# A change to a kernel

A Trainium2 kernel in raw Bass. Each change is traced through the code before it is run; then its result is given, and at the end why.

## The inputs

From the reference program:

~~~python
D_MODEL = 1024
BATCH = 1
SEQ = 256
DEPTH = 2
CHUNK = 64
HEAD_DIM = 64
ATTN_WIDTH = D_MODEL // 2
RWKV_WIDTH = D_MODEL - ATTN_WIDTH
N_Q_HEADS = ATTN_WIDTH // HEAD_DIM
N_KV_HEADS = 2
GQA_GROUP = N_Q_HEADS // N_KV_HEADS
KV_WIDTH = N_KV_HEADS * HEAD_DIM
WINDOW = 128
WINDOW_CHUNKS = WINDOW // CHUNK
N_RWKV_HEADS = RWKV_WIDTH // HEAD_DIM
DECAY_LORA = max(32, int(round(1.8 * D_MODEL ** 0.5 / 32)) * 32)
AAA_LORA = max(32, int(round(1.8 * D_MODEL ** 0.5 / 32)) * 32)
GATE_LORA = max(32, int(round(0.6 * D_MODEL ** 0.8 / 32)) * 32)
RWKV_LNX_EPS = 64e-5
PEER_HEADS = 8
PEER_TOPK = 16
N_SUBKEYS = 128
N_EXPERTS = N_SUBKEYS * N_SUBKEYS
PEER_HALF = 128
PEER_TOKEN_BLOCK = 128
PLE_DIM = 256
NORM_EPS = 1e-6
NEG_INF = -1e30
OFF_Q = 0
OFF_K = OFF_Q + ATTN_WIDTH
OFF_V = OFF_K + KV_WIDTH
OFF_RWKV = OFF_V + KV_WIDTH
RWKV_IN = 3 * RWKV_WIDTH + DECAY_LORA + AAA_LORA + GATE_LORA
IN_WIDTH = OFF_RWKV + RWKV_IN
kernel_name = "hybrid_swa_rwkv7_peer_block"
~~~

## The kernel

This version passes the check below. Parts that the changes do not touch are left out, as marked.

~~~python
from contextlib import ExitStack
import numpy as np
import concourse.bass as bass
from concourse import mybir
F32 = mybir.dt.float32
F32R = mybir.dt.float32r
BF16 = mybir.dt.bfloat16
U32 = mybir.dt.uint32
ALU = mybir.AluOpType
ACT = mybir.ActivationFunctionType
AX = mybir.AxisListType
P = 128
DEPTH, SEQ, D = 2, 256, 1024
TB = SEQ // P
KT = D // P
CHUNK, HD, NH, NKV = 64, 64, 8, 2
NCHUNK = SEQ // CHUNK
EPS, LNX_EPS = 1e-6, 64e-5
# ... lines 19 to 22 left out
PH, TOPK, NSUB = 8, 16, 128
# ... lines 24 to 37 left out
C_GMIX, C_GFFN, C_GPLE, C_BIN, C_MU = 0, 8, 16, 24, 45
# ... lines 39 to 49 left out
def projection_tile(layer, stage, k):
    slab, first = {"in": (S_IN, 0), "out": (S_OUT, IN_TILES), "wq": (S_WQ, IN_TILES + KT), "ple": (S_GATE, N_PRE)}[stage]
    peer = stage == "ple"
    return Tile(layer, slab + k // 2, k % 2, layer * N_ALL + first + k + 2 * NSUB * peer, layer * DVE_ALL + first + k + NSUB * peer)
def hybrid_encoder(nc, x, w_slabs, peer_slabs, vecs, consts, p_t, g_final, out):
    with ExitStack() as ctx:
        def sem(name):
            return ctx.enter_context(nc.semaphore(name))
# ... lines 58 to 60 left out
        xres = place("xres", 0, [TB, D])
        hTh = place("hTh", 2048, [KT, SEQ], F32R)
        hTl = place("hTl", 4096, [KT, SEQ], F32R)
# ... lines 64 to 68 left out
        stat = place("stat", 19168, [256])
        M = 19424
        high = place("high", M, [DEEP, D], F32R)
        low = place("low", M + DEEP * D, [DEEP, D], F32R)
        R = M + 8192
        zeros = place("zeros", R + 25088, [P])
        praw = place("praw", R + 24064, [DEPTH, 2, SEQ])
        xn = place("xn", R, [TB, D])
        gfin = place("gfin", R + 6144, [D])
        obuf = place("obuf", R + 8192, [TB, D])
# ... lines 79 to 89 left out
        rnorm = place("rnorm", M + 7168, [4, SEQ])
# ... lines 91 to 93 left out
        X = place("X", M + 4096, [TB * NH, P])
# ... lines 95 to 99 left out
        yc = place("yc", R + 2048, [TB, 512])
        ysq = place("ysq", R + 3072, [TB, 512])
# ... lines 102 to 132 left out
        sc = place("sc", R + 12288, [TB, HC, NSUB])
# ... lines 134 to 144 left out
        sgm = place("sgm", R + 2048, [TB, D])
        ptmp = place("ptmp", R + 4096, [TB, D])
        PS = ctx.enter_context(nc.psum_tensor("PS", [P, 8, 512], F32))
        ident = cst[:, K_ID:K_ID + P]
        ones2 = cst[:, K_ONES:K_ONES + P]
        iota = cst[:, K_IOTA:K_IOTA + NSUB]
        iota16 = cst[:, K_IOTA16:K_IOTA16 + TOPK]
        ssq, rstd = stat[:, 0:2], stat[:, 2:4]
        amax, anm, arow, asink, aden = (stat[:, 8 + 16 * i:24 + 16 * i] for i in range(5))
        gmean, gvar = stat[:, 96:112], stat[:, 112:128]
        assq, arstd = stat[:, 128:130], stat[:, 130:132]
# ... lines 156 to 167 stand in the diff
        pT_ps, pT_ready, pv_ps, ao_ready, ao_ssq, ao_ms, ao_rms, ao_normed, aoT_ps, yTa_hi, yTa_ready = (
            sem(n) for n in ("pT_ps", "pT_ready", "pv_ps", "ao_ready", "ao_ssq", "ao_ms", "ao_rms", "ao_normed", "aoT_ps", "yTa_hi", "yTa_ready"))
        lora_in, lora_ps, gates_ready, g_ready = (sem(n) for n in ("lora_in", "lora_ps", "gates_ready", "g_ready"))
        sqk_ready, kss_ps, kss_max, knorm, csum_ready, decay_ready = (
            sem(n) for n in ("sqk_ready", "kss_ps", "kss_max", "knorm", "csum_ready", "decay_ready"))
        rk_ready, bonus_ps, bonus_ready, bkt_ready, tok_ps, tok_ready = (
            sem(n) for n in ("rk_ready", "bonus_ps", "bonus_ready", "bkt_ready", "tok_ps", "tok_ready"))
        prod_ps, prod_ready, mt_ready, m_ps, xm_ready, px_ready, xp_ps, xpt_ps = (
            sem(n) for n in ("prod_ps", "prod_ready", "mt_ready", "m_ps", "xm_ready", "px_ready", "xp_ps", "xpt_ps"))
        rhs_ps, rhs_ready, sa_ps, sa_ready, y_ps, y_ready, st_ps, st_ready = (
            sem(n) for n in ("rhs_ps", "rhs_ready", "sa_ps", "sa_ready", "y_ps", "y_ready", "st_ps", "st_ready"))
        yc_ready, ysq_ready, yv_ready, ystd, yn_ready, yT_ps, yg_ready, yTr_hi, yTr_ready = (
            sem(n) for n in ("yc_ready", "ysq_ready", "yv_ready", "ystd", "yn_ready", "yT_ps", "yg_ready", "yTr_hi", "yTr_ready"))
        q_ready, psc_ps, psc_ready = (sem(n) for n in ("q_ready", "psc_ps", "psc_ready"))
        bd_ready, bexp_ready, slot_ready, slot_ps, slot_T = (sem(n) for n in ("bd_ready", "bexp_ready", "slot_ready", "slot_ps", "slot_T"))
        is_i2_made, hots_made, spread_ps, gated = (sem(n) for n in ("is_i2_made", "hots_made", "spread_ps", "gated"))
        ga_ready, w_hi, w_lo, peer_ps = (sem(n) for n in ("ga_ready", "w_hi", "w_lo", "peer_ps"))
        sgm_ready, ple_sum = (sem(n) for n in ("sgm_ready", "ple_sum"))
        out_ready, out_done = sem("out_ready"), sem("out_done")
        dve_step, act_step, pool_step = sem("dve_step"), sem("act_step"), sem("pool_step")
        block = ctx.enter_context(nc.Block())
        def raw(slab, part):
            return ring[:, slab % RING, part * D:(part + 1) * D]
        c0 = [N_ALL * L + N_PRE for L in range(DEPTH)]
# ... lines 192 to 198 stand in the diff
                sp.dma_start(ring[:, n % RING, :], src).then_inc(filled[n % RING], 16)
            def wait_free(L, n):
                before, Lb = (n - RING, L) if n >= RING else (S_GATE + n if n else S_PLE, L - 1)
                if Lb < 0:
                    return
                if before == S_LORA:
                    sp.wait_ge(lora_ps, 3 * (Lb + 1))
                elif before < S_LORA:
                    sp.wait_ge(low_dve, projection_tile(Lb, "in", min(2 * before + 1, IN_TILES - 1)).low + 1)
                elif before < S_WQ:
                    sp.wait_ge(low_dve, projection_tile(Lb, "out", 2 * (before - S_OUT) + 1).low + 1)
                elif before < S_PEER:
                    sp.wait_ge(low_dve, projection_tile(Lb, "wq", 2 * (before - S_WQ) + 1).low + 1)
                elif before >= S_GATE:
                    sp.wait_ge(low_dve, projection_tile(Lb, "ple", 2 * (before - S_GATE) + 1).low + 1)
                else:
                    sp.wait_ge(low_dve, v0[L] + NSUB - 2 * (S_GATE - 1 - before))
            for L in range(DEPTH):
                for n in range(S_PEER + RING):
                    wait_free(L, n)
                    load(L, n, w_slabs[L, n] if n < S_PEER else peer_slabs[L, n - S_PEER])
                    if L == 0 and n == RING - 1:
                        sp.dma_start(praw[:], p_t).then_inc(in_p, 16)
                with sp.Fori(0, (S_UV - S_PEER) // RING) as i:
                    for j in range(RING):
                        sp.wait_ge(low_pool, NSUB * L + 2 * (RING * i + j) + 2)
                        load(L, j, peer_slabs[L, RING * i + (j + RING)])
                with sp.Fori(0, (S_VV - S_UV) // RING) as i:
                    for j in range(RING):
                        sp.wait_ge(low_dve, v0[L] + RING * i + (j + 1))
                        load(L, j, peer_slabs[L, RING * i + (j + S_UV - S_PEER + RING)])
                with sp.Fori(0, (S_GATE - S_VV) // RING - 1) as i:
                    for j in range(RING):
                        sp.wait_ge(low_dve, v0[L] + HELD + 2 * (RING * i + j) + 2)
                        load(L, j, peer_slabs[L, RING * i + (j + S_VV - S_PEER + RING)])
# ... lines 234 to 249 stand in the diff
                        pool.wait_ge(m_ps, 4 * LEVELS * L + 4 * (lv - 1))
# ... lines 251 to 256 stand in the diff
                    pool.tensor_tensor(low[:, b], ring[:, place, half * D:(half + 1) * D], high[:, b].bitcast(F32), ALU.subtract).then_inc(low_pool, 1)
                with pool.Fori(0, HELD // 8) as i:
                    for j in range(8):
                        split_u(8 * i + j, j % 2, j // 2 % RING, c0[L] + 8 * i + j, j)
# ... lines 261 to 266 stand in the diff
            def link(ins):
                steps[0] += 1
                ins.then_inc(act_step, 1)
                act.wait_ge(act_step, steps[0])
            def split(tile):
                if tile.count >= DEEP:
# ... lines 273 to 297 stand in the diff
                for m in range(IN_TILES):
                    tile = projection_tile(L, "in", m)
                    act.wait_ge(part_used, tile.count + 1)
                    src = PS[:, 4 + m % 4, 0:SEQ]
                    if m < RW_TILES:
                        act.activation(fpad[:, m, 1:SEQ + 1], src, ACT.Identity, bias=V[:, C_BIN + m:C_BIN + m + 1]).then_inc(in_evac, 1)
                    elif m < T_K:
                        if m == T_Q:
                            act.wait_ge(bq_ready, L + 1)
                        act.activation(aT[:, m - T_Q], src, ACT.Identity, bias=bq8[:, m - T_Q:m - T_Q + 1], scale=HD ** -0.5).then_inc(in_evac, 1)
                    else:
                        act.activation(aT[:, m - T_Q], src, ACT.Identity, bias=V[:, C_BIN + m:C_BIN + m + 1]).then_inc(in_evac, 1)
                    if m + 4 < IN_TILES:
                        split(projection_tile(L, "in", m + 4))
                act.wait_ge(vtA_ps, L + 1)
                act.copy(vtA[:], PS[:, 0, 0:TB * P]).then_inc(vtA_ready, 1)
                for tb in range(TB):
                    act.wait_ge(nm_ready, TB * L + tb + 1)
                    lg = lg1 if tb else lg0
                    for h in range(NH):
                        c = tb * NH + h
                        act.activation(lg[:, h], lg[:, h], ACT.Exp, bias=anm[:, c:c + 1], accum_out=arow[:, c:c + 1])
                    act.activation(asink[:, tb * NH:(tb + 1) * NH], asink[:, tb * NH:(tb + 1) * NH], ACT.Exp).then_inc(p_ready, 1)
# ... lines 321 to 323 left out
                        act.copy(PT0[:, 4 * n:4 * n + 4], PS[:, 1 + n].rearrange("p (a b) -> p a b", a=4)).then_inc(pT_ready, 1)
                    else:
                        act.copy(PT1[:, 2 * (n - 2):2 * (n - 1)], PS[:, 2 + n].rearrange("p (a c b) -> p a c b", a=2, c=2)).then_inc(pT_ready, 1)
# ... lines 327 to 334 stand in the diff
                act.wait_ge(mixed, L + 1)
                act.activation(xw_t[0:64], fm[0:64, T_LORA], ACT.Tanh).then_inc(lora_in, 1)
                act.activation(xg_s[:, :, :], fm[:, T_GATE:T_GATE + 2], ACT.Sigmoid).then_inc(lora_in, 1)
                act.wait_ge(lora_ps, 3 * L + 1)
                act.wait_ge(yTa_ready, L + 1)
                for t in range(4):
                    ins = act.activation(sw[:, t], PS[:, t // 2, (t % 2) * SEQ:(t % 2 + 1) * SEQ], ACT.Sigmoid, bias=V[:, C_W0 + t:C_W0 + t + 1])
                ins.then_inc(gates_ready, 1)
                act.wait_ge(lora_ps, 3 * L + 2)
                for t in range(4):
                    ins = act.activation(avec[:, t], PS[:, 2 + t // 2, (t % 2) * SEQ:(t % 2 + 1) * SEQ], ACT.Sigmoid, bias=V[:, C_A0 + t:C_A0 + t + 1])
# ... lines 346 to 353 stand in the diff
                act.wait_ge(csum_ready, 2 * L + 2)
                act.activation(wprev[:], cprev[:], ACT.Exp, scale=-EXP_MINUS_HALF).then_inc(decay_ready, 1)
                for n, dst in enumerate((vtok, btok, ktok)):
                    act.wait_ge(tok_ps, 3 * L + n + 1)
                    act.copy(dst[:], PS[:, 2 * n:2 * n + 2]).then_inc(tok_ready, 1)
# ... lines 359 to 362 left out
                for c in range(NCHUNK):
                    o = 64 * (c % 2)
                    act.wait_ge(sa_ps, NCHUNK * L + c + 1)
                    act.copy(sa[o:o + 64], PS[o:o + 64, 1]).then_inc(sa_ready, 1)
# ... lines 367 to 375 stand in the diff
                act.copy(hTh[:, 4:8], ytmp[:]).then_inc(yTr_hi, 1)
                for k in range(4, KT):
# ... lines 378 to 384 stand in the diff
                    act.copy(qT[:, m], PS[:, 4 + m % 4, 0:SEQ]).then_inc(q_ready, 1)
                    if m + 4 < HC:
                        split(projection_tile(L, "wq", m + 4))
# ... lines 388 to 390 left out
                def split_tile(count, j, place, half, fill):
                    act.wait_ge(part_used, c0[L] + count - DEEP + 1)
                    act.wait_ge(filled[place], fill)
                    act.copy(high[:, (c0[L] + j) % DEEP], ring[:, place, half * D:(half + 1) * D]).then_inc(part_hi, 1)
# ... lines 395 to 398 left out
                def split_uv(i, j, v):
                    if v:
                        act.wait_ge(low_pool, NSUB * L + HELD + 1 + RING * i + j)
# ... lines 402 to 446 left out
                with act.Fori(0, HELD // RING - 1) as i:
                    for j in range(RING):
                        s = RING * i + j
                        act.wait_ge(w_lo, NSUB * L + 1 + s)
# ... lines 451 to 454 left out
                for s in range(HELD - RING, HELD):
                    act.wait_ge(w_lo, NSUB * L + 1 + s)
# ... lines 457 to 475 left out
                for lo, hi in ((0, QT // 8), (QT // 8, HELD // 8 - 1)):
                    with act.Fori(lo, hi) as i:
                        for j in range(8):
                            late(8 * i + j, i, j, lo == 0)
                for j in range(7):
# ... lines 481 to 493 stand in the diff
            def link(ins):
# ... lines 495 to 527 stand in the diff
                dve.tensor_scalar(bq8, V[:, C_BIN + T_Q:C_BIN + T_K], HD ** -0.5, None, ALU.mult).then_inc(bq_ready, 1)
                dve.memset(fpad[:, :, 0:1], 0.0).then_inc(dve_step, 1)
                steps[0] += 1
                dve.wait_ge(dve_step, steps[0])
                for m in range(RW_TILES):
                    split(projection_tile(L, "in", m + 4))
                    dve.wait_ge(in_evac, IN_TILES * L + m + 1)
                    link(dve.tensor_tensor(fm[:, m], fpad[:, m, 0:SEQ], fpad[:, m, 1:SEQ + 1], ALU.subtract))
                    ins = dve.scalar_tensor_tensor(fm[:, m], fm[:, m], V[:, C_MU + m:C_MU + m + 1], fpad[:, m, 1:SEQ + 1], ALU.mult, ALU.add)
                ins.then_inc(mixed, 1)
                for m in range(RW_TILES + 4, IN_TILES):
                    split(projection_tile(L, "in", m))
                sinks = V[:, C_SINK:C_SINK + NH]
                for tb in range(TB):
# ... lines 542 to 545 left out
                    for h in range(NH):
                        bank = 4 + h // 2 if tb else 1 + h // 4
                        at = (h % 2) * 2 * P if tb else (h % 4) * P
                        ins = dve.scalar_tensor_tensor(lg[:, h], dist, -SLOPES[h], PS[:, bank, at:at + nk], ALU.mult, ALU.add)
                    link(ins)
                    c = slice(tb * NH, (tb + 1) * NH)
                    link(dve.tensor_reduce(amax[:, c], lg[:], AX.X, ALU.max))
                    link(dve.tensor_tensor(amax[:, c], amax[:, c], sinks, ALU.max))
                    dve.tensor_scalar(anm[:, c], amax[:, c], -1.0, None, ALU.mult)
                    dve.tensor_tensor(asink[:, c], sinks, amax[:, c], ALU.subtract).then_inc(nm_ready, 1)
                for tb in range(TB):
                    c = slice(tb * NH, (tb + 1) * NH)
                    dve.wait_ge(p_ready, TB * L + tb + 1)
                    link(dve.tensor_tensor(aden[:, c], arow[:, c], asink[:, c], ALU.add))
                    link(dve.reciprocal(aden[:, c], aden[:, c]))
                    dve.wait_ge(pv_ps, TB * L + tb + 1)
                    dve.tensor_tensor(ao[:, tb].rearrange("p (h d) -> p h d", h=NH),
                                      PS[:, 0 if tb else 3].rearrange("p (h d) -> p h d", h=NH),
                                      bc(aden[:, c], HD), ALU.mult).then_inc(ao_ready, 1)
# ... lines 565 to 571 stand in the diff
                for k in range(4):
                    dve.wait_ge(yTa_hi, 4 * L + k // 2 * 2 + 2)
                    ins = dve.scalar_tensor_tensor(hTl[:, k], PS[:, 4 + k // 2, (k % 2) * SEQ:(k % 2 + 1) * SEQ], V[:, C_AN + k:C_AN + k + 1],
                                                   hTh[:, k].bitcast(F32), ALU.mult, ALU.subtract)
                ins.then_inc(yTa_ready, 1)
                for t in range(4):
                    ins = dve.tensor_scalar(kk[:, t], fm[:, 4 + t], V[:, C_KK + t:C_KK + t + 1], None, ALU.mult)
                link(ins)
                dve.tensor_tensor(sqk[:], kk[:], kk[:], ALU.mult).then_inc(sqk_ready, 1)
                dve.wait_ge(gates_ready, 2 * L + 1)
                for t in range(4):
                    ins = dve.tensor_tensor_scan(csum[:, t], cst[:, K_RESET:K_RESET + SEQ], sw[:, t], 0.0, ALU.mult, ALU.add)
# ... lines 584 to 587 left out
                dve.tensor_scalar(rnorm[:], PS[:, 6:8].rearrange("p a (b c) -> p (a b) c", b=2), 1e-24, None, ALU.max).then_inc(kss_max, 1)
                dve.wait_ge(gates_ready, 2 * L + 2)
                for t in range(4):
                    ins = dve.tensor_scalar(kmod[:, t], avec[:, t], 1.0, V[:, C_KA + t:C_KA + t + 1], ALU.subtract, ALU.mult)
                link(ins)
                link(dve.scalar_tensor_tensor(kmod[:], kmod[:], 1.0, fm[:, 4:8], ALU.add, ALU.mult))
                for t in range(4):
# ... lines 595 to 601 stand in the diff
                v8 = lambda t: t[:].rearrange("p a (b c) -> p (a b) c", b=TB)
                dve.tensor_tensor(bt[:], bvec[:], winv[:], ALU.mult)
                dve.tensor_tensor(kt[:], kmod[:], winv[:], ALU.mult).then_inc(bkt_ready, 1)
                arv = ar[:].rearrange("p a b c d -> p (a b) c d")
                dve.scalar_tensor_tensor(arv[:, :, 0], v8(kk), -1.0, v8(wprev), ALU.mult, ALU.mult)
                dve.tensor_tensor(arv[:, :, 1], fm[:, 0:4].rearrange("p a (b c) -> p (a b) c", b=TB), v8(wcum), ALU.mult).then_inc(bkt_ready, 1)
                dve.wait_ge(bonus_ps, L + 1)
                dve.tensor_tensor(bonus_v[:], PS[:, 6:8].rearrange("p a (b c) -> p (a b) c", b=2), fm[:, 8:12], ALU.mult).then_inc(bonus_ready, 1)
                pm = cst[:, K_PMASK:K_PMASK + 256].unsqueeze(1).broadcast_to([P, 2, 256])
                for n in range(16):
                    dve.wait_ge(prod_ps, 16 * L + n + 1)
                    dve.tensor_tensor(prods[:, n].rearrange("p (a b) -> p a b", a=2),
                                      PS[:, 6 + n % 2].rearrange("p (a b) -> p a b", a=2), pm, ALU.mult).then_inc(prod_ready, 1)
                for lv in range(LEVELS):
                    for g in range(4):
                        gs = slice(4 * g, 4 * g + 4)
                        four = lambda a: a.rearrange("p (a b) -> p a b", a=4)
                        if lv == 0:
                            dve.wait_ge(m_ps, 4 * LEVELS * L + g + 1)
                            dve.wait_ge(mt_ready, LEVELS * L + 1)
                            eye = ident.unsqueeze(1).broadcast_to([P, 4, P])
                            dve.tensor_tensor(XT[:, gs], Mt[:, 0, gs], eye, ALU.add)
                            dve.tensor_tensor(X[:, gs], four(PS[:, g]), eye, ALU.add).then_inc(xm_ready, 1)
# ... lines 625 to 627 left out
                        if lv < LEVELS - 1:
                            dve.tensor_tensor(XT[:, gs], XT[:, gs], four(PS[:, g]), ALU.add)
                            dve.tensor_tensor(X[:, gs], X[:, gs], four(PS[:, 4 + g]), ALU.add).then_inc(xm_ready, 1)
                        else:
                            dve.tensor_tensor(XT[:, gs], XT[:, gs], four(PS[:, g]), ALU.add).then_inc(xm_ready, 1)
# ... lines 633 to 635 left out
                for c in range(NCHUNK):
# ... lines 637 to 642 left out
                    for b in range(2):
                        hr = slice(64 * b, 64 * b + 64)
                        src = PS[hr, 3, 0:4 * HD].rearrange("p (a b) -> p a b", a=4)
                        wend = wcum[hr, :, 64 * c + 63:64 * c + 64].broadcast_to([64, 4, HD])
                        state = ST[hr, c % 2, :, hr]
                        if c:
                            link(dve.tensor_tensor(state, ST[hr, (c - 1) % 2, :, hr], src, ALU.add))
                            ins = dve.tensor_tensor(state, state, wend, ALU.mult)
                        else:
                            ins = dve.tensor_tensor(state, src, wend, ALU.mult)
                    ins.then_inc(st_ready, 1)
                dve.wait_ge(y_ready, NCHUNK * (L + 1))
                y16 = ytok[:].rearrange("p a (h d) -> p (a h) d", h=NH)
                yc16 = yc[:].rearrange("p a (h d) -> p (a h) d", h=NH)
                link(dve.tensor_reduce(gmean, y16, AX.X, ALU.add))
# ... lines 658 to 667 stand in the diff
                dve.wait_ge(yT_ps, L + 1)
                for t in range(4):
                    ins = dve.tensor_scalar(ytmp[:, t], PS[:, 4 + t // 2, (t % 2) * SEQ:(t % 2 + 1) * SEQ],
                                            V[:, C_LNW + t:C_LNW + t + 1], V[:, C_LNB + t:C_LNB + t + 1], ALU.mult, ALU.add)
                link(ins)
                link(dve.tensor_tensor(ytmp[:], ytmp[:], bonus_v[:], ALU.add))
                dve.wait_ge(g_ready, L + 1)
                dve.tensor_tensor(ytmp[:], ytmp[:], gT[:], ALU.mult).then_inc(yg_ready, 1)
                dve.wait_ge(yTr_hi, L + 1)
                dve.tensor_tensor(hTl[:, 4:8], ytmp[:], hTh[:, 4:8].bitcast(F32), ALU.subtract).then_inc(yTr_ready, 1)
                for k in range(4, KT):
                    split(projection_tile(L, "out", k))
                dve.wait_ge(part_used, projection_tile(L, "out", KT - 1).count + 1)
# ... lines 681 to 688 stand in the diff
                for k in range(4, HC):
                    split(projection_tile(L, "wq", k))
                def split_tile(count, j, place, half):
                    dve.wait_ge(part_hi, c0[L] + 1 + count)
                    b = (c0[L] + j) % DEEP
                    dve.tensor_tensor(low[:, b], ring[:, place, half * D:(half + 1) * D], high[:, b].bitcast(F32), ALU.subtract).then_inc(low_dve, 1)
# ... lines 695 to 708 left out
                for tb in range(TB):
                    dve.wait_ge(psc_ready, 8 * L + 4 * (tb + 1))
                    top16(HC, NSUB, lambda r: sc[:, tb, r], topv, topi)
# ... lines 712 to 728 left out
                    dve.tensor_tensor(s3, bestv[:], bestv[:, :, 0:1].broadcast_to([P, PH, TOPK]), ALU.subtract).then_inc(bd_ready, 1)
# ... lines 730 to 732 left out
                    dve.tensor_tensor(s3, s3, bc(gsum, TOPK), ALU.mult).then_inc(slot_ready, 1)
# ... lines 734 to 739 left out
                def one_hots(g, group, b, chunk):
                    if L or not isinstance(g, int) or g > 1:
                        dve.wait_ge(spread_ps, g0 - 1 + g)
                    dve.tensor_tensor(is_i2[:, b], iota[:, QT * chunk:QT * (chunk + 1)].unsqueeze(1).broadcast_to([P, GROUP, QT]),
                                      sT[:, 1, bass.ds(GROUP * group, GROUP)].unsqueeze(2).broadcast_to([P, GROUP, QT]), ALU.is_equal).then_inc(is_i2_made, 1)
# ... lines 745 to 747 left out
                    dve.tensor_tensor(hot2[:, b], is_i2[:, b].unsqueeze(2).broadcast_to([P, GROUP, 3, QT]),
                                      gate_parts[:, bass.ds(GROUP * group, GROUP)].unsqueeze(3).broadcast_to([P, GROUP, 3, QT]), ALU.mult).then_inc(hots_made, 1)
                def apply_gates(g, group, b, chunk):
                    dve.wait_ge(spread_ps, g0 + 1 + g)
                    acts = GA[:, chunk % 2 * QT:chunk % 2 * QT + QT, bass.ds(GROUP * group, GROUP)]
                    dve.tensor_tensor(acts, acts, PS[:, 4 + b, 0:GROUP * QT].rearrange("p (t i) -> p i t", t=GROUP), ALU.mult).then_inc(gated, 1)
                def split_w(s, place, j):
                    dve.wait_ge(w_hi, NSUB * L + 1 + s)
# ... lines 756 to 761 left out
                dve.wait_ge(ga_ready, NSUB * L + QT)
# ... lines 763 to 779 left out
                for chunk in (1, 2):
                    s0 = QT * (chunk - 1)
                    dve.wait_ge(ga_ready, NSUB * L + QT * (chunk + 1))
# ... lines 783 to 796 left out
                dve.wait_ge(ga_ready, NSUB * (L + 1))
# ... lines 798 to 812 left out
                for j in range(7):
                    split_vv(HELD - 8 + j + 1, j + 1)
                    split_w(NSUB - 8 + j + 1, HELD - 8 + j + 1, j + 1)
                for k in range(4):
                    split(projection_tile(L, "ple", k))
                dve.wait_ge(peer_ps, L + 1)
# ... lines 819 to 866 stand in the diff
                            for s in range(2):
                                ins = mm(PS[:, bank0 + 2 * tb + s], h[:, k, tb * P:(tb + 1) * P], w[:, b, s * 512:(s + 1) * 512],
                                         start=k == 0 and c == 0, stop=k == ktiles - 1 and c == 2)
                    ins.then_inc(part_used, 1)
            pe.wait_ge(in_c, 16)
            pe.wait_ge(zeros_made, 1)
            for L in range(DEPTH):
                V = vec[:, L]
                norm(3 * L)
# ... lines 876 to 882 stand in the diff
                ins.then_inc(vtA_ps, 1)
                for tb in range(TB):
                    nk = P * (tb + 1)
                    for h in range(NH):
# ... lines 887 to 891 left out
                for tb in range(TB):
                    pe.wait_ge(p_ready, TB * L + tb + 1)
                    for h in range(NH):
# ... lines 895 to 900 left out
                for tb in range(TB):
                    pe.wait_ge(pT_ready, 6 * L + (6 if tb else 2))
                    pe.wait_ge(vtA_ready, L + 1)
                    for h in range(NH):
                        for s in range(tb + 1):
                            ins = mm(PS[:, 0 if tb else 3, h * HD:(h + 1) * HD], PT1[:, h, s] if tb else PT0[:, h],
# ... lines 907 to 924 left out
                for t in range(4):
                    dst = PS[:, 4 + t // 2, (t % 2) * SEQ:(t % 2 + 1) * SEQ]
# ... lines 927 to 933 left out
                pe.wait_ge(kss_max, L + 1)
# ... lines 935 to 978 left out
                for c in range(NCHUNK):
# ... lines 980 to 995 left out
                    if c < NCHUNK - 1:
                        for h in range(NH):
                            hr = slice(64 * (h % 2), 64 * (h % 2) + 64)
                            dst = PS[hr, 3, (h // 2) * HD:(h // 2 + 1) * HD]
                            mm(dst, btok[rows, tb, h * HD:(h + 1) * HD], sa[rows, h * HD:(h + 1) * HD], start=True, stop=False)
                            ins = mm(dst, ktok[rows, tb, h * HD:(h + 1) * HD], vtok[rows, tb, h * HD:(h + 1) * HD], start=False, stop=True)
# ... lines 1002 to 1004 left out
                    for t in range(4):
                        if c:
                            mm(PS[rows, 2, t * P:(t + 1) * P], ar[:, t, tb, 1, cols], ST[:, (c - 1) % 2, t], start=True, stop=False)
                        for h in (2 * t, 2 * t + 1):
                            dst = PS[rows, 2, h * HD:(h + 1) * HD]
                            mm(dst, prods[:, tb * NH + h, 128 + o:128 + o + 64], sa[:, h * HD:(h + 1) * HD], start=c == 0, stop=False)
                            ins = mm(dst, prods[:, tb * NH + h, 384 + o:384 + o + 64], vtok[:, tb, h * HD:(h + 1) * HD], start=False, stop=c == 0 or h % 2 == 1)
                    ins.then_inc(y_ps, 1)
                pe.wait_ge(yn_ready, L + 1)
                for t in range(4):
                    for tb in range(TB):
                        ins = pe.transpose(PS[:, 4 + t // 2, (t % 2) * SEQ + tb * P:(t % 2) * SEQ + (tb + 1) * P], yc[:, tb, t * P:(t + 1) * P], ident)
                ins.then_inc(yT_ps, 1)
                pe.wait_ge(yTr_ready, L + 1)
                token_rows(L, "out", 0, hTh, hTl, KT, 0)
                norm(3 * L + 1)
# ... lines 1021 to 1027 stand in the diff
                        hc = 4 * (n % 4) + j
                        keys = V[:, C_KEYS + (hc % 2) * NSUB:C_KEYS + (hc % 2 + 1) * NSUB]
                        ins = mm(PS[:, n, j * P:(j + 1) * P], qT[:, hc, (n // 4) * P:(n // 4 + 1) * P], keys, start=True, stop=True)
                    ins.then_inc(psc_ps, 1)
# ... lines 1032 to 1035 left out
                def hidden(e, j, b):
                    pe.wait_ge(low_pool, NSUB * L + 1 + e)
                    if L or not isinstance(e, int) or e > 1:
                        pe.wait_ge(ga_ready, NSUB * L - 1 + e)
                    b, n = (c0[L] + b) % DEEP, 0
                    for k in range(KT):
                        ks = slice(k * P, (k + 1) * P)
                        for u, h in ((high, hTh), (high, hTl), (low, hTh)):
                            ins = mm(PS[:, 6 + j % 2, 0:SEQ], u[:, b, ks], h[:, k], start=n == 0, stop=n == 3 * KT - 1)
# ... lines 1045 to 1054 left out
                def spend(e, j, b):
                    pe.wait_ge(low_dve, v0[L] + 1 + e)
                    pe.wait_ge(w_lo, NSUB * L + 1 + e)
# ... lines 1058 to 1094 left out
                with pe.Fori((HELD + QT) // 4, NSUB // 4) as i:
                    for j in range(4):
                        spend(4 * i + j, j, j)
                for n in range(4):
# ... lines 1099 to 1105 stand in the diff
def shape_constants():
    c = np.zeros((P, NCONST), np.float32)
    i = np.arange(P)
    s, t = i[:, None], i[None, :]
    same = s // CHUNK == t // CHUNK
    c[:, K_ID:K_ID + P] = s == t
    c[:, K_ONES:K_ONES + P] = s // HD == t // HD
# ... lines 1113 to 1118 left out
    for k0, q0, nk in ((K_DIST0, 0, P), (K_DIST1, P, 2 * P)):
        q, key = q0 + i[:, None], np.arange(nk)[None, :]
        back = q // CHUNK - key // CHUNK
        c[:, k0:k0 + nk] = np.where((back >= 0) & (back <= 1), np.abs(q - key), 1e33)
    c[:, K_IOTA:K_IOTA + NSUB] = i[None, :]
# ... lines 1124 to 1144 left out
    for L in range(DEPTH):
# ... lines 1146 to 1184 left out
~~~

## The check

Each version is built for the chip and then run in the instruction-level simulator with its race detector on. The run must end, and the outputs must be finite and agree with the reference within bounds. A version can fail by a data race, a semaphore race, a deadlock, NaN or inf, wrong values, a read of memory that it has not written, or a refusal by the build. The simulator fills memory that was never written with NaN and refuses most reads of bytes that still belong to an earlier tile.

## Change 1, to the kernel above

~~~diff
--- before.py
+++ after.py
@@ -156,12 +156,11 @@
         gsum = stat[:, 136:144]
         bq8 = stat[:, 144:148]
         junk = PS
-        in_x, in_c, in_v, in_p, in_g, p_hi, p_lo = (sem(n) for n in ("in_x", "in_c", "in_v", "in_p", "in_g", "p_hi", "p_lo"))
+        in_x0, in_x1, in_c, in_v, in_p, in_g, p_hi, p_lo = (sem(n) for n in ("in_x0", "in_x1", "in_c", "in_v", "in_p", "in_g", "p_hi", "p_lo"))
         filled = [sem(f"filled{i}") for i in range(RING)]
         part_hi, low_dve, low_pool, part_used = (sem(n) for n in ("part_hi", "low_dve", "low_pool", "part_used"))
         zeros_made = sem("zeros_made")
-        sumsq, mean_sq, rms, xn_ready, xT_ps, hT_hi, hT_lo = (
-            sem(n) for n in ("sumsq", "mean_sq", "rms", "xn_ready", "xT_ps", "hT_hi", "hT_lo"))
+        sumsq, rms, xn_ready, xT_ps, hT_hi, hT_lo = (sem(n) for n in ("sumsq", "rms", "xn_ready", "xT_ps", "hT_hi", "hT_lo"))
         x_ready = sem("x_ready")
         bq_ready, in_evac, mixed = (sem(n) for n in ("bq_ready", "in_evac", "mixed"))
         vtA_ps, vtA_ready, sc_ps, nm_ready, p_ready = (sem(n) for n in ("vtA_ps", "vtA_ready", "sc_ps", "nm_ready", "p_ready"))
@@ -192,7 +191,8 @@
         v0 = [DVE_ALL * L + N_PRE for L in range(DEPTH)]
         @block.sync
         def _(sp):
-            sp.dma_start(xres[:], x).then_inc(in_x, 16)
+            for tb in range(TB):
+                sp.dma_start(xres[:, tb], x[:, tb]).then_inc((in_x0, in_x1)[tb], 16)
             sp.dma_start(cst[:], consts).then_inc(in_c, 16)
             sp.dma_start(vec[:], vecs).then_inc(in_v, 16)
             def load(layer, n, src):
@@ -234,16 +234,26 @@
                 for n in range(S_GATE, S_PLE + 1):
                     wait_free(L, n)
                     load(L, n, w_slabs[L, S_PEER + n - S_GATE])
-            sp.wait_ge(ple_sum, DEPTH)
+            sp.wait_ge(low_dve, v0[DEPTH - 1] + NSUB + 1)
             sp.dma_start(gfin[:], g_final).then_inc(in_g, 16)
-            sp.wait_ge(out_ready, TB)
-            sp.dma_start(out, obuf[:]).then_inc(out_done, 16)
-            sp.wait_ge(out_done, 16)
+            for tb in range(TB):
+                sp.wait_ge(out_ready, tb + 1)
+                sp.dma_start(out[:, tb], obuf[:, tb]).then_inc(out_done, 16)
+            sp.wait_ge(out_done, 16 * TB)
         @block.gpsimd
         def _(pool):
             pool.memset(zeros[:], 0.0).then_inc(zeros_made, 1)
             pool.wait_ge(in_c, 16)
+            def norm(r):
+                for tb in range(TB):
+                    pool.wait_ge(sumsq, TB * r + tb + 1)
+                    pool.tensor_scalar(rstd[:, tb:tb + 1], ssq[:, tb:tb + 1], EPS, -0.5, ALU.add, ALU.pow).then_inc(rms, 1)
             for L in range(DEPTH):
+                norm(3 * L)
+                pool.wait_ge(ao_ms, L + 1)
+                pool.tensor_scalar(arstd, assq, -0.5, None, ALU.pow).then_inc(ao_rms, 1)
+                pool.wait_ge(kss_max, L + 1)
+                pool.tensor_scalar(rnorm[:], rnorm[:], -0.5, None, ALU.pow).then_inc(knorm, 1)
                 for lv in range(LEVELS):
                     pool.wait_ge(prod_ready, 16 * (L + 1))
                     if lv >= 2:
@@ -251,6 +261,9 @@
                         pool.wait_ge(xm_ready, 4 * LEVELS * L + 4 * (lv - 1))
                     mask = cst[:, K_LMASK + lv * P:K_LMASK + (lv + 1) * P].unsqueeze(1).broadcast_to([P, 16, P])
                     pool.tensor_tensor(Mt[:, lv % 2], prods[:, :, 0:P], mask, ALU.mult).then_inc(mt_ready, 1)
+                pool.wait_ge(yv_ready, L + 1)
+                pool.tensor_scalar(gvar, gvar, LNX_EPS, -0.5, ALU.add, ALU.pow).then_inc(ystd, 1)
+                norm(3 * L + 1)
                 def split_u(e, half, place, count, j):
                     pool.wait_ge(part_hi, count + 1)
                     b = (c0[L] + j) % DEEP
@@ -261,6 +274,8 @@
                 with pool.Fori(0, (NSUB - HELD) // RING) as i:
                     for j in range(RING):
                         split_u(RING * i + (j + HELD), 0, j, c0[L] + C_UV + 2 * j + 2 * RING * i, 2 * j)
+                norm(3 * L + 2)
+            norm(3 * DEPTH)
         @block.scalar
         def _(act):
             steps = [0]
@@ -273,25 +288,30 @@
                     act.wait_ge(part_used, tile.count - DEEP + 1)
                 act.wait_ge(filled[tile.slab % RING], 16 * fills(tile.layer, tile.slab))
                 act.copy(high[:, tile.count % DEEP], raw(tile.slab, tile.half)).then_inc(part_hi, 1)
-            def norm(r, xs_ready, gain):
-                act.wait_ge(x_ready, xs_ready) if xs_ready else act.wait_ge(in_x, 16)
-                for tb in range(TB):
-                    act.activation(xn[:, tb], xres[:, tb], ACT.Square, accum_out=ssq[:, tb:tb + 1]).then_inc(sumsq, 1)
-                act.wait_ge(mean_sq, r + 1)
-                act.activation(rstd, ssq, ACT.Sqrt).then_inc(rms, 1)
+            def norm(r, gain, meanwhile=None):
+                for tb in range(TB):
+                    if r:
+                        act.wait_ge(x_ready, TB * (r - 1) + tb + 1)
+                    else:
+                        act.wait_ge((in_x0, in_x1)[tb], 16)
+                    act.activation(xn[:, tb], xres[:, tb], ACT.Square, scale=D ** -0.5, accum_out=ssq[:, tb:tb + 1]).then_inc(sumsq, 1)
                 if gain is None:
                     return
+                if meanwhile:
+                    meanwhile()
                 for k in range(KT):
                     act.wait_ge(xT_ps, 4 * r + k // 2 + 1)
                     act.activation(hTh[:, k], PS[:, k // 2, (k % 2) * SEQ:(k % 2 + 1) * SEQ], ACT.Identity, scale=gain[:, k:k + 1]).then_inc(hT_hi, 1)
-            act.wait_ge(in_v, 16)
             for L in range(DEPTH):
                 V = vec[:, L]
+                def first_tiles():
+                    for k in range(4):
+                        split(projection_tile(L, "in", k))
+                    if L == 0:
+                        act.wait_ge(in_v, 16)
                 if L:
-                    act.wait_ge(ple_sum, L)
-                for k in range(4):
-                    split(projection_tile(L, "in", k))
-                norm(3 * L, 3 * L, V[:, C_GMIX:C_GMIX + KT])
+                    first_tiles()
+                norm(3 * L, V[:, C_GMIX:C_GMIX + KT], None if L else first_tiles)
                 if L == 0:
                     act.wait_ge(in_p, 16)
                     act.copy(pTh[:], praw[:]).then_inc(p_hi, 1)
@@ -327,8 +347,6 @@
                 act.wait_ge(ao_ready, TB * (L + 1))
                 for tb in range(TB):
                     act.activation(PS[:, 6 + tb], ao[:, tb], ACT.Square, accum_out=assq[:, tb:tb + 1]).then_inc(ao_ssq, 1)
-                act.wait_ge(ao_ms, L + 1)
-                act.activation(arstd, assq, ACT.Sqrt).then_inc(ao_rms, 1)
                 for k in range(4):
                     act.wait_ge(aoT_ps, 2 * L + k // 2 + 1)
                     act.activation(hTh[:, k], PS[:, 4 + k // 2, (k % 2) * SEQ:(k % 2 + 1) * SEQ], ACT.Identity, scale=V[:, C_AN + k:C_AN + k + 1]).then_inc(yTa_hi, 1)
@@ -346,8 +364,6 @@
                 ins.then_inc(gates_ready, 1)
                 act.wait_ge(lora_ps, 3 * L + 3)
                 act.copy(gT[:], PS[:, 4:6].rearrange("p a (b c) -> p (a b) c", b=2)).then_inc(g_ready, 1)
-                act.wait_ge(kss_max, L + 1)
-                act.activation(rnorm[:], rnorm[:], ACT.Sqrt).then_inc(knorm, 1)
                 act.wait_ge(csum_ready, 2 * L + 1)
                 act.activation(wcum[:], csum[:], ACT.Exp, scale=-EXP_MINUS_HALF).then_inc(decay_ready, 1)
                 act.activation(winv[:], csum[:], ACT.Exp, scale=EXP_MINUS_HALF).then_inc(decay_ready, 1)
@@ -367,9 +383,7 @@
                     act.wait_ge(y_ps, NCHUNK * L + c + 1)
                     act.copy(ytok[o:o + 64, c // 2], PS[o:o + 64, 2]).then_inc(y_ready, 1)
                 act.wait_ge(yc_ready, L + 1)
-                act.activation(ysq[:], yc[:], ACT.Square).then_inc(ysq_ready, 1)
-                act.wait_ge(yv_ready, L + 1)
-                act.activation(gvar, gvar, ACT.Sqrt).then_inc(ystd, 1)
+                act.activation(ysq[:], yc[:], ACT.Square, scale=HD ** -0.5).then_inc(ysq_ready, 1)
                 for k in range(4):
                     split(projection_tile(L, "out", k))
                 act.wait_ge(yg_ready, L + 1)
@@ -378,7 +392,7 @@
                     split(projection_tile(L, "out", k))
                 for k in range(4):
                     split(projection_tile(L, "wq", k))
-                norm(3 * L + 1, 3 * L + 1, V[:, C_GFFN:C_GFFN + KT])
+                norm(3 * L + 1, V[:, C_GFFN:C_GFFN + KT])
                 for m in range(HC):
                     tile = projection_tile(L, "wq", m)
                     act.wait_ge(part_used, tile.count + 1)
@@ -481,13 +495,13 @@
                     late(HELD - 8 + j, HELD // 8 - 1, j, False, j < 5)
                 for k in range(4):
                     split(projection_tile(L, "ple", k))
-                norm(3 * L + 2, 3 * L + 2, V[:, C_GPLE:C_GPLE + KT])
+                norm(3 * L + 2, V[:, C_GPLE:C_GPLE + KT])
                 for k in range(4, 10):
                     split(projection_tile(L, "ple", k))
                 act.wait_ge(part_used, projection_tile(L, "ple", KT - 1).count + 1)
                 for n in range(4):
                     act.activation(sgm[:, n // 2, (n % 2) * 512:(n % 2 + 1) * 512], PS[:, n], ACT.Sigmoid).then_inc(sgm_ready, 1)
-            norm(3 * DEPTH, 3 * DEPTH, None)
+            norm(3 * DEPTH, None)
         @block.vector
         def _(dve):
             steps = [0]
@@ -495,33 +509,33 @@
                 steps[0] += 1
                 ins.then_inc(dve_step, 1)
                 dve.wait_ge(dve_step, steps[0])
-            def mean_square(r):
-                dve.wait_ge(sumsq, TB * (r + 1))
-                dve.tensor_scalar(ssq, ssq, 1.0 / D, EPS, ALU.mult, ALU.add).then_inc(mean_sq, 1)
-                dve.wait_ge(rms, r + 1)
-                link(dve.reciprocal(rstd, rstd))
             def split(tile):
                 dve.wait_ge(part_hi, tile.count + 1)
                 b = tile.count % DEEP
                 dve.tensor_tensor(low[:, b], raw(tile.slab, tile.half), high[:, b].bitcast(F32), ALU.subtract).then_inc(low_dve, 1)
-            def norm(r, gain):
-                mean_square(r)
-                for tb in range(TB):
+            def norm(r, gain, meanwhile=None):
+                for tb in range(TB):
+                    dve.wait_ge(rms, TB * r + tb + 1)
                     dve.tensor_scalar(xn[:, tb], xres[:, tb], rstd[:, tb:tb + 1], None, ALU.mult).then_inc(xn_ready, 1)
+                if meanwhile:
+                    meanwhile()
                 for k in range(KT):
                     dve.wait_ge(hT_hi, KT * r + k // 2 * 2 + 2)
                     dve.scalar_tensor_tensor(hTl[:, k], PS[:, k // 2, (k % 2) * SEQ:(k % 2 + 1) * SEQ], gain[:, k:k + 1],
                                              hTh[:, k].bitcast(F32), ALU.mult, ALU.subtract).then_inc(hT_lo, 1)
             def bc(col, n):
                 return col.unsqueeze(2).broadcast_to([P, col.shape[1], n])
-            dve.wait_ge(in_x, 16)
-            dve.wait_ge(in_v, 16)
-            dve.wait_ge(in_c, 16)
             for L in range(DEPTH):
                 V = vec[:, L]
-                for k in range(4):
-                    split(projection_tile(L, "in", k))
-                norm(3 * L, V[:, C_GMIX:C_GMIX + KT])
+                def first_tiles():
+                    for k in range(4):
+                        split(projection_tile(L, "in", k))
+                    if L == 0:
+                        dve.wait_ge(in_v, 16)
+                        dve.wait_ge(in_c, 16)
+                if L:
+                    first_tiles()
+                norm(3 * L, V[:, C_GMIX:C_GMIX + KT], None if L else first_tiles)
                 if L == 0:
                     dve.wait_ge(p_hi, 1)
                     dve.tensor_tensor(pTl[:], praw[:], pTh[:].bitcast(F32), ALU.subtract).then_inc(p_lo, 1)
@@ -565,7 +579,6 @@
                 dve.wait_ge(ao_ssq, TB * (L + 1))
                 dve.tensor_scalar(assq, assq, 1.0 / 512, EPS, ALU.mult, ALU.add).then_inc(ao_ms, 1)
                 dve.wait_ge(ao_rms, L + 1)
-                link(dve.reciprocal(arstd, arstd))
                 for tb in range(TB):
                     ins = dve.tensor_scalar(ao[:, tb], ao[:, tb], arstd[:, tb:tb + 1], None, ALU.mult)
                 ins.then_inc(ao_normed, 1)
@@ -595,7 +608,6 @@
                     ins = dve.scalar_tensor_tensor(rkprod[:, t], fm[:, t], V[:, C_RK + t:C_RK + t + 1], kmod[:, t], ALU.mult, ALU.mult)
                 ins.then_inc(rk_ready, 1)
                 dve.wait_ge(knorm, L + 1)
-                link(dve.reciprocal(rnorm[:], rnorm[:]))
                 link(dve.tensor_tensor(kk[:], kk[:], rnorm[:], ALU.mult))
                 link(dve.tensor_tensor(bvec[:], kk[:], avec[:], ALU.mult))
                 dve.wait_ge(decay_ready, 3 * (L + 1))
@@ -658,10 +670,8 @@
                 link(dve.tensor_scalar(gmean, gmean, -1.0 / HD, None, ALU.mult))
                 dve.tensor_tensor(yc16, y16, bc(gmean, HD), ALU.add).then_inc(yc_ready, 1)
                 dve.wait_ge(ysq_ready, L + 1)
-                link(dve.tensor_reduce(gvar, ysq[:].rearrange("p a (h d) -> p (a h) d", h=NH), AX.X, ALU.add))
-                dve.tensor_scalar(gvar, gvar, 1.0 / HD, LNX_EPS, ALU.mult, ALU.add).then_inc(yv_ready, 1)
+                dve.tensor_reduce(gvar, ysq[:].rearrange("p a (h d) -> p (a h) d", h=NH), AX.X, ALU.add).then_inc(yv_ready, 1)
                 dve.wait_ge(ystd, L + 1)
-                link(dve.reciprocal(gvar, gvar))
                 dve.tensor_tensor(yc16, yc16, bc(gvar, HD), ALU.mult).then_inc(yn_ready, 1)
                 for k in range(4):
                     split(projection_tile(L, "out", k))
@@ -681,8 +691,9 @@
                 for n in range(4):
                     s = slice((n % 2) * 512, (n % 2 + 1) * 512)
                     ins = dve.tensor_tensor(xres[:, n // 2, s], xres[:, n // 2, s], PS[:, n], ALU.add)
-                ins.then_inc(x_ready, 1)
-                dve.wait_ge(x_ready, 3 * L + 1)
+                    if n % 2:
+                        ins.then_inc(x_ready, 1)
+                dve.wait_ge(x_ready, TB * (3 * L + 1))
                 for k in range(4):
                     split(projection_tile(L, "wq", k))
                 norm(3 * L + 1, V[:, C_GFFN:C_GFFN + KT])
@@ -819,48 +830,52 @@
                 for n in range(4):
                     s = slice((n % 2) * 512, (n % 2 + 1) * 512)
                     ins = dve.tensor_tensor(xres[:, n // 2, s], xres[:, n // 2, s], PS[:, n], ALU.add)
-                ins.then_inc(x_ready, 1)
-                dve.wait_ge(x_ready, 3 * L + 2)
+                    if n % 2:
+                        ins.then_inc(x_ready, 1)
+                dve.wait_ge(x_ready, TB * (3 * L + 2))
                 norm(3 * L + 2, V[:, C_GPLE:C_GPLE + KT])
                 for k in range(4, 10):
                     split(projection_tile(L, "ple", k))
                 dve.wait_ge(part_used, projection_tile(L, "ple", KT + 1).count + 1)
-                dve.wait_ge(sgm_ready, 4 * (L + 1))
                 for n in range(4):
                     s = slice((n % 2) * 512, (n % 2 + 1) * 512)
-                    ins = dve.tensor_tensor(ptmp[:, n // 2, s], sgm[:, n // 2, s], PS[:, 4 + n], ALU.mult)
-                link(ins)
-                dve.tensor_tensor(xres[:], xres[:], ptmp[:], ALU.add).then_inc(x_ready, 1)
-                dve.wait_ge(x_ready, 3 * (L + 1))
-                dve.engine_nop().then_inc(ple_sum, 1)
-            mean_square(3 * DEPTH)
+                    dve.wait_ge(sgm_ready, 4 * L + n + 1)
+                    link(dve.tensor_tensor(ptmp[:, n // 2, s], sgm[:, n // 2, s], PS[:, 4 + n], ALU.mult))
+                    ins = dve.tensor_tensor(xres[:, n // 2, s], xres[:, n // 2, s], ptmp[:, n // 2, s], ALU.add)
+                    if n % 2:
+                        ins.then_inc(x_ready, 1)
+                dve.wait_ge(x_ready, TB * 3 * (L + 1))
             dve.wait_ge(in_g, 16)
             for tb in range(TB):
+                dve.wait_ge(rms, TB * 3 * DEPTH + tb + 1)
                 dve.scalar_tensor_tensor(obuf[:, tb], xres[:, tb], rstd[:, tb:tb + 1], gfin[:], ALU.mult, ALU.mult).then_inc(out_ready, 1)
         @block.tensor
         def _(pe):
             mm = pe.matmul
             def norm(r):
-                pe.wait_ge(xn_ready, TB * (r + 1))
-                for k in range(KT):
-                    for tb in range(TB):
+                for tb in range(TB):
+                    pe.wait_ge(xn_ready, TB * r + tb + 1)
+                    for k in range(KT):
                         ins = pe.transpose(PS[:, k // 2, (k % 2) * SEQ + tb * P:(k % 2) * SEQ + (tb + 1) * P], xn[:, tb, k * P:(k + 1) * P], ident)
-                    if k % 2:
-                        ins.then_inc(xT_ps, 1)
-                pe.wait_ge(hT_lo, KT * (r + 1))
-            def channel_rows(tile, dst):
+                        if tb == TB - 1 and k % 2:
+                            ins.then_inc(xT_ps, 1)
+            def channel_rows(tile, dst, norm=None):
                 pe.wait_ge(low_dve, tile.low + 1)
                 b, n = tile.count % DEEP, 0
                 for k in range(KT):
+                    if norm is not None:
+                        pe.wait_ge(hT_lo, KT * norm + k + 1)
                     ks = slice(k * P, (k + 1) * P)
                     for w, h in ((high, hTh), (high, hTl), (low, hTh)):
                         ins = mm(dst, w[:, b, ks], h[:, k], start=n == 0, stop=n == 3 * KT - 1)
                         n += 1
                 ins.then_inc(part_used, 1)
-            def token_rows(L, stage, k0, hi, lo, ktiles, bank0):
+            def token_rows(L, stage, k0, hi, lo, ktiles, bank0, norm=None):
                 for k in range(ktiles):
                     tile = projection_tile(L, stage, k0 + k)
                     pe.wait_ge(low_dve, tile.low + 1)
+                    if norm is not None:
+                        pe.wait_ge(hT_lo, KT * (norm + 1))
                     b = tile.count % DEEP
                     for tb in range(TB):
                         for c, (h, w) in enumerate(((hi, high), (hi, low), (lo, high))):
@@ -876,7 +891,7 @@
                 for m in range(IN_TILES):
                     if m >= 4:
                         pe.wait_ge(in_evac, IN_TILES * L + m - 3)
-                    channel_rows(projection_tile(L, "in", m), PS[:, 4 + m % 4, 0:SEQ])
+                    channel_rows(projection_tile(L, "in", m), PS[:, 4 + m % 4, 0:SEQ], None if m else 3 * L)
                 pe.wait_ge(in_evac, IN_TILES * (L + 1))
                 for tb in range(TB):
                     ins = pe.transpose(PS[:, 0, tb * P:(tb + 1) * P], aT[:, T_V - T_Q, tb * P:(tb + 1) * P], ident)
@@ -1021,7 +1036,7 @@
                 for m in range(HC):
                     if m >= 4:
                         pe.wait_ge(q_ready, HC * L + m - 3)
-                    channel_rows(projection_tile(L, "wq", m), PS[:, 4 + m % 4, 0:SEQ])
+                    channel_rows(projection_tile(L, "wq", m), PS[:, 4 + m % 4, 0:SEQ], None if m else 3 * L + 1)
                 pe.wait_ge(q_ready, HC * (L + 1))
                 for n in range(8):
                     for j in range(4):
@@ -1099,7 +1114,7 @@
                     ins = mm(PS[:, n], zeros[:], cst[:, 0:512], start=False, stop=True, skip_group_check=True)
                 ins.then_inc(peer_ps, 1)
                 norm(3 * L + 2)
-                token_rows(L, "ple", 0, hTh, hTl, KT, 0)
+                token_rows(L, "ple", 0, hTh, hTl, KT, 0, 3 * L + 2)
                 if L == 0:
                     pe.wait_ge(p_lo, 1)
                 token_rows(L, "ple", KT, pTh[:, L], pTl[:, L], 2, 4)
~~~

### Trace

1. The diff in order.
- Semaphores: in_x becomes in_x0 and in_x1; mean_sq goes.
- SP: x arrives in two DMAs; gfin is fetched on low_dve instead of ple_sum; out leaves in two DMAs, with one wait for 32.
- Pool: computes rstd, arstd, rnorm and gvar by `ALU.pow`.
- ACT: loses its Sqrt calls and the waits on ao_ms, kss_max, yv_ready and ple_sum; Square is scaled; x_ready is waited per half.
- DVE: loses the reciprocals and mean_square; x_ready counts two per norm; first_tiles moves behind xn in layer 0; sgm_ready is taken per bank.
- PE: transposes go tb-outermost; the hT_lo wait moves into channel_rows and token_rows.

2. Input. Could DVE read xres before it lands, since its in_x wait is gone? ACT waits in_x0 or in_x1 for 16, Square increments sumsq, Pool waits `TB * r + tb + 1` (1, then 2), increments rms, and DVE waits the same numbers. The chain orders both halves. Each half has its own semaphore, as the Trainium skill's DMA page advises for transfers in flight. vec is first read by ACT and DVE as gain after first_tiles, which waits in_v in layer 0. PE reads keys from vec much later, behind hT_lo from DVE. PE and Pool wait in_c themselves.

3. The rms numbers. Norms r = 0 to 6 give Pool two increments each, 14 in all. Pool's stream runs 3L, 3L+1, 3L+2 per layer, then 6; ACT and DVE meet them in that order. Final DVE wait: 12+tb+1 = 13, 14. ssq for r+1 is rewritten by ACT only after x_ready, which DVE gives after consuming rms of r, so Pool's read is over. rstd's rewrite is behind the same chain.

4. x_ready. Per layer there are three places with two increments each, 6 per layer. ACT waits `TB * (r - 1) + tb + 1`: r=1 gives 1, 2; r=3 gives 5, 6; r=6 gives 11, 12. DVE reaches 2(3L+1), 2(3L+2), 6(L+1) at the same places. The first count follows the add for n=1, when both column halves of tb 0 are done, because DVE work is FIFO. ACT then reads xres tb 0 and writes xn tb 0 while DVE works on tb 1 and banks 2, 3 (6, 7 in the PLE part): disjoint bytes. In the PLE part ptmp starts at R+4096 and sgm at R+2048, clear of xn's R to R+2048.

5. Arithmetic. Square with scale D**-0.5 sums to the mean; Pool adds EPS and raises to -0.5: the old 1/sqrt. assq keeps DVE's 1/512 and EPS, then pow. ysq is scaled by HD**-0.5, so its sum is the mean; Pool adds LNX_EPS. rnorm is clamped at 1e-24, giving at most 1e12. All operands are SBUF stat or rnorm, so Pool's ban on PSUM is not touched. The Trainium skill does not say whether Pool takes pow; no printed line objects.

6. Pool as a deadlock source. Before norm(3L+1) it waits, in order, sumsq, ao_ms, kss_max, prod_ready with m_ps and xm_ready, yv_ready, sumsq. DVE produces ao_ms, kss_max, products and yv_ready in that program order, each needing only the Pool result just before it (rms, ao_rms, knorm, mt_ready, ystd). split_u follows norm(3L+1), and hidden needs low_pool only after the wq stage. norm(3L+2) comes after the last split_u, while sumsq there comes after all peers. No cycle.

7. Layer 0 order of splits. ACT does its two Squares, then four splits, then the evacuations; DVE writes xn twice, then waits part_hi 1 to 4. The first high tiles need only filled. DVE's hT_lo follows. PE transposes need only xn_ready, so nothing waits backwards.

8. PE norm. tb 0 transposes touch banks 0 to 3 after xn_ready 2r+1. Could a bank still be read? DVE's xn follows its x_ready wait, behind the adds from PS 0 to 3, and in the PLE case behind sgm_ready for all four banks. xT_ps is incremented at tb=1, k=1,3,5,7: bank k//2 is then complete, since PE matmuls finish in program order, and ACT waits 4r+k//2+1. Later PE writes are in other banks. The transposes accumulate nothing, so the new order inside a bank cannot disturb a sum.

9. hT_lo. channel_rows for m=0 waits KT*norm+k+1 per k, for `3 * L` and `3 * L + 1`; DVE's k-th increment follows hT_hi for that pair, so hTh[k] and hTl[k] exist. It writes bank 4 while ACT and DVE read banks 0 to 3. Bank 4's older readers (ple product, yT) are ahead of xn on DVE. By m=1 every k is covered. token_rows "ple" writes banks 0 to 3, and waits for all eight first, so no reader remains.

10. Removed ACT waits. After ao_ms goes, ACT next waits aoT_ps, which follows ao_normed. After yv_ready goes, ACT splits "out" tiles into high, M to M+4096, while DVE reduces ysq at R+3072: no overlap, and yc_ready orders everything earlier on DVE. After kss_max goes, ACT may write wcum and winv after csum_ready 2L+1 while PE reads sqk and DVE forms cprev. Would those buffers share bytes? Their places are left out. Nothing printed shows an overlap.

11. DVE after removed links. arstd, gvar and rnorm are read after ao_rms, ystd and knorm, Pool's completion increments. Earlier DVE writes of kk are linked. ptmp is linked before its add. yc16 is written by DVE and then scaled after ystd, which descends from yc_ready through ACT.

12. gfin. `sp.wait_ge(low_dve, v0[DEPTH - 1] + NSUB + 1)` passes once the first PLE tile of layer 1 is split, into R+6144 to R+7168. DVE has then issued and finished every split_vv and split_w, and ACT its late copies, since the PLE part_hi follows them. DEEP-slot reuse lets up to three spend trips remain on PE, reading high, low (below R) and the split gate weights. Where those weights lie is left out; no printed placement puts them at R+6144. Later users xn, sgm, ptmp (to R+6144) and obuf (R+8192) are clear of it. In_g still gates DVE.

13. Output. out_ready 1 releases the DMA of obuf tb 0 while tb 1 is written: disjoint. out_done is waited only at 32, so no partial count is trusted. out[:, tb] matches obuf[:, tb]. Layer 1 ACT first_tiles without ple_sum is held by part_used and filled inside split.

14. Forecast. The riskiest new access is the early gfin fetch, closed for DVE and ACT by the low_dve count and for PE only as far as the unseen placement allows; the lifted kss_max wait is next. Counts, arithmetic and bank orders all close, so a pass is expected.

Verdict before the run: it passes the check (chance of passing: 80 in 100).

### Result

The version was refused by the build.

~~~text
AssertionError: tensor_scalar on nc.gpsimd: op0=add and op1=pow must each be one of bypass, add, subtract, mult, max, min, is_equal, is_gt, is_ge, is_le, is_lt, the Pool engine's TENSOR_SCALAR op set (neuron-cc: NCC_IXCG966 "Instruction engine check failed (Pool)"; a bit-vector op pair is a Vector-engine-only form there, NCC_IBIR766). not_equal and the bit-vector ops run on nc.vector.tensor_scalar; divide, pow, mod and abs_max on neither engine's tensor_scalar
  line 1197, in kernel: hybrid_encoder(nc, *args, out)
  line 243, in hybrid_encoder: @block.gpsimd
  line 252, in _: norm(3 * L)
  line 250, in norm: pool.tensor_scalar(rstd[:, tb:tb + 1], ssq[:, tb:tb + 1], EPS, -0.5, ALU.add, ALU.pow).then_inc(rms, 1)
~~~

## Trying a fix

The build stops at `norm(3 * L)` in the Pool block: `tensor_scalar` there may not use `ALU.pow`, and the message adds that pow runs on neither engine's `tensor_scalar`. Moving the call to DVE would therefore meet the same refusal. Step 5 found no printed objection to pow. The diff has the slip four times: `rstd`, `arstd`, `rnorm`, `gvar`. A repair must supply 1/sqrt from accepted instructions. The version before the change used ACT Sqrt and a DVE reciprocal, so those return at all four places. For `rstd` they run per half: DVE adds `EPS` to one `ssq` column, ACT takes its root, DVE inverts it. The scaled Squares already give the mean, so only `EPS` or `LNX_EPS` is added; `assq` and `rnorm` keep their DVE preparation. Pool then has no work left in the norms.

~~~diff
--- before.py
+++ after.py
@@ -161,5 +161,6 @@
         part_hi, low_dve, low_pool, part_used = (sem(n) for n in ("part_hi", "low_dve", "low_pool", "part_used"))
         zeros_made = sem("zeros_made")
-        sumsq, rms, xn_ready, xT_ps, hT_hi, hT_lo = (sem(n) for n in ("sumsq", "rms", "xn_ready", "xT_ps", "hT_hi", "hT_lo"))
+        sumsq, mean_sq, rms, xn_ready, xT_ps, hT_hi, hT_lo = (
+            sem(n) for n in ("sumsq", "mean_sq", "rms", "xn_ready", "xT_ps", "hT_hi", "hT_lo"))
         x_ready = sem("x_ready")
         bq_ready, in_evac, mixed = (sem(n) for n in ("bq_ready", "in_evac", "mixed"))
@@ -245,14 +246,5 @@
             pool.memset(zeros[:], 0.0).then_inc(zeros_made, 1)
             pool.wait_ge(in_c, 16)
-            def norm(r):
-                for tb in range(TB):
-                    pool.wait_ge(sumsq, TB * r + tb + 1)
-                    pool.tensor_scalar(rstd[:, tb:tb + 1], ssq[:, tb:tb + 1], EPS, -0.5, ALU.add, ALU.pow).then_inc(rms, 1)
             for L in range(DEPTH):
-                norm(3 * L)
-                pool.wait_ge(ao_ms, L + 1)
-                pool.tensor_scalar(arstd, assq, -0.5, None, ALU.pow).then_inc(ao_rms, 1)
-                pool.wait_ge(kss_max, L + 1)
-                pool.tensor_scalar(rnorm[:], rnorm[:], -0.5, None, ALU.pow).then_inc(knorm, 1)
                 for lv in range(LEVELS):
                     pool.wait_ge(prod_ready, 16 * (L + 1))
@@ -262,7 +254,4 @@
                     mask = cst[:, K_LMASK + lv * P:K_LMASK + (lv + 1) * P].unsqueeze(1).broadcast_to([P, 16, P])
                     pool.tensor_tensor(Mt[:, lv % 2], prods[:, :, 0:P], mask, ALU.mult).then_inc(mt_ready, 1)
-                pool.wait_ge(yv_ready, L + 1)
-                pool.tensor_scalar(gvar, gvar, LNX_EPS, -0.5, ALU.add, ALU.pow).then_inc(ystd, 1)
-                norm(3 * L + 1)
                 def split_u(e, half, place, count, j):
                     pool.wait_ge(part_hi, count + 1)
@@ -275,6 +264,4 @@
                     for j in range(RING):
                         split_u(RING * i + (j + HELD), 0, j, c0[L] + C_UV + 2 * j + 2 * RING * i, 2 * j)
-                norm(3 * L + 2)
-            norm(3 * DEPTH)
         @block.scalar
         def _(act):
@@ -296,4 +283,7 @@
                         act.wait_ge((in_x0, in_x1)[tb], 16)
                     act.activation(xn[:, tb], xres[:, tb], ACT.Square, scale=D ** -0.5, accum_out=ssq[:, tb:tb + 1]).then_inc(sumsq, 1)
+                for tb in range(TB):
+                    act.wait_ge(mean_sq, TB * r + tb + 1)
+                    act.activation(rstd[:, tb:tb + 1], ssq[:, tb:tb + 1], ACT.Sqrt).then_inc(rms, 1)
                 if gain is None:
                     return
@@ -348,4 +338,6 @@
                 for tb in range(TB):
                     act.activation(PS[:, 6 + tb], ao[:, tb], ACT.Square, accum_out=assq[:, tb:tb + 1]).then_inc(ao_ssq, 1)
+                act.wait_ge(ao_ms, L + 1)
+                act.activation(arstd, assq, ACT.Sqrt).then_inc(ao_rms, 1)
                 for k in range(4):
                     act.wait_ge(aoT_ps, 2 * L + k // 2 + 1)
@@ -365,4 +357,6 @@
                 act.wait_ge(lora_ps, 3 * L + 3)
                 act.copy(gT[:], PS[:, 4:6].rearrange("p a (b c) -> p (a b) c", b=2)).then_inc(g_ready, 1)
+                act.wait_ge(kss_max, L + 1)
+                act.activation(rnorm[:], rnorm[:], ACT.Sqrt).then_inc(knorm, 1)
                 act.wait_ge(csum_ready, 2 * L + 1)
                 act.activation(wcum[:], csum[:], ACT.Exp, scale=-EXP_MINUS_HALF).then_inc(decay_ready, 1)
@@ -385,4 +379,6 @@
                 act.wait_ge(yc_ready, L + 1)
                 act.activation(ysq[:], yc[:], ACT.Square, scale=HD ** -0.5).then_inc(ysq_ready, 1)
+                act.wait_ge(yv_ready, L + 1)
+                act.activation(gvar, gvar, ACT.Sqrt).then_inc(ystd, 1)
                 for k in range(4):
                     split(projection_tile(L, "out", k))
@@ -514,7 +510,12 @@
                 b = tile.count % DEEP
                 dve.tensor_tensor(low[:, b], raw(tile.slab, tile.half), high[:, b].bitcast(F32), ALU.subtract).then_inc(low_dve, 1)
+            def half_rstd(r, tb):
+                dve.wait_ge(sumsq, TB * r + tb + 1)
+                dve.tensor_scalar(ssq[:, tb:tb + 1], ssq[:, tb:tb + 1], EPS, None, ALU.add).then_inc(mean_sq, 1)
+                dve.wait_ge(rms, TB * r + tb + 1)
+                link(dve.reciprocal(rstd[:, tb:tb + 1], rstd[:, tb:tb + 1]))
             def norm(r, gain, meanwhile=None):
                 for tb in range(TB):
-                    dve.wait_ge(rms, TB * r + tb + 1)
+                    half_rstd(r, tb)
                     dve.tensor_scalar(xn[:, tb], xres[:, tb], rstd[:, tb:tb + 1], None, ALU.mult).then_inc(xn_ready, 1)
                 if meanwhile:
@@ -580,4 +581,5 @@
                 dve.tensor_scalar(assq, assq, 1.0 / 512, EPS, ALU.mult, ALU.add).then_inc(ao_ms, 1)
                 dve.wait_ge(ao_rms, L + 1)
+                link(dve.reciprocal(arstd, arstd))
                 for tb in range(TB):
                     ins = dve.tensor_scalar(ao[:, tb], ao[:, tb], arstd[:, tb:tb + 1], None, ALU.mult)
@@ -609,4 +611,5 @@
                 ins.then_inc(rk_ready, 1)
                 dve.wait_ge(knorm, L + 1)
+                link(dve.reciprocal(rnorm[:], rnorm[:]))
                 link(dve.tensor_tensor(kk[:], kk[:], rnorm[:], ALU.mult))
                 link(dve.tensor_tensor(bvec[:], kk[:], avec[:], ALU.mult))
@@ -671,6 +674,8 @@
                 dve.tensor_tensor(yc16, y16, bc(gmean, HD), ALU.add).then_inc(yc_ready, 1)
                 dve.wait_ge(ysq_ready, L + 1)
-                dve.tensor_reduce(gvar, ysq[:].rearrange("p a (h d) -> p (a h) d", h=NH), AX.X, ALU.add).then_inc(yv_ready, 1)
+                link(dve.tensor_reduce(gvar, ysq[:].rearrange("p a (h d) -> p (a h) d", h=NH), AX.X, ALU.add))
+                dve.tensor_scalar(gvar, gvar, LNX_EPS, None, ALU.add).then_inc(yv_ready, 1)
                 dve.wait_ge(ystd, L + 1)
+                link(dve.reciprocal(gvar, gvar))
                 dve.tensor_tensor(yc16, yc16, bc(gvar, HD), ALU.mult).then_inc(yn_ready, 1)
                 for k in range(4):
@@ -848,5 +853,5 @@
             dve.wait_ge(in_g, 16)
             for tb in range(TB):
-                dve.wait_ge(rms, TB * 3 * DEPTH + tb + 1)
+                half_rstd(3 * DEPTH, tb)
                 dve.scalar_tensor_tensor(obuf[:, tb], xres[:, tb], rstd[:, tb:tb + 1], gfin[:], ALU.mult, ALU.mult).then_inc(out_ready, 1)
         @block.tensor
~~~

No pow remains. Per norm, `sumsq`, `mean_sq` and `rms` each rise by two, matching `TB * r + tb + 1`. ACT issues both Squares before its first Sqrt, and DVE has given both `x_ready` counts before it enters a norm, so neither engine waits in a ring. `mean_sq` takes one semaphore more. The restored kss_max and yv_ready waits also close step 10's doubts. What remains is a second fault hidden by the build stop, chiefly the early `gfin` fetch over bytes of unseen placement. Chance of passing: 80 in 100.

The patched version passed the check.

The run confirms the build, the values and the restored waits together; no hunk was tested alone, and nothing was run on a chip. The patch cures the fault for the check. It gives up the move of the square roots to Pool, and with it the lifted ACT waits on `ao_ms`, `kss_max` and `yv_ready`; the per-half norms, split DMAs, scaled Squares and early `gfin` fetch stay. The forecast's "close step 10's doubts" overstates: step 10 left only the `kss_max` case open.

## Why change 1 failed

An ALU op is legal only where the instruction's op set on its engine holds it; the set is stated by the build's message. Before the change these lines were protected by taking the root with `ACT.Sqrt` on ScalarE and inverting it with `dve.reciprocal` on VectorE, so no `tensor_scalar` was ever asked for a power.

On a chip. The build refuses this version, so no program exists and nothing reaches a chip.

The trace in hindsight. Step 5 went wrong at "no printed line objects": it closed a new op on a new engine by the absence of an objection. The step checked memory (SBUF, not PSUM) and arithmetic, but not whether the op belongs to the instruction's set. Every Pool compute call printed before the change is a `memset` or a `tensor_tensor` with mult or subtract. That should have made a build refusal the leading risk; the exact op set is printed in the message.

Step 1's "with one wait for 32" agrees with `16 * TB`. In step 3 the 14 increments and the final waits 13 and 14 recount correctly, as do step 4's x_ready values. Step 14 named the early gfin fetch and the lifted kss_max wait as the riskiest places. The patched version keeps the early fetch and passed; it restores the kss_max wait, so its run says nothing of that one. Step 14 did not name the moved op.

To carry over. When a change moves arithmetic to another engine, or gives an instruction an ALU op that it did not use before, check each ALU op against that engine's op set for that very instruction, and count an op the passing kernel never uses there as an open risk of refusal.
